# A change to a kernel

A Trainium2 kernel in Tile for eight cores. Each change is traced through the code before it is run; then its result is given, and at the end why.

## The inputs

From the reference program:

~~~python
D_MODEL = 1024
BATCH = 1
SEQ = 512
DEPTH = 2
N_MIXERS = 2
N_HGRN_LAYERS = (DEPTH + 1) // 2
N_DSA_LAYERS = DEPTH // 2
HGRN_EXPAND = 128
HGRN_HEADS = D_MODEL // HGRN_EXPAND
HGRN_DK = HGRN_EXPAND
HGRN_DV = D_MODEL // HGRN_HEADS
HGRN_CHUNK = 32
ATT_HEADS = 16
ATT_HEAD_DIM = D_MODEL // ATT_HEADS
ATT_KV_HEADS = 2
ATT_GROUP = ATT_HEADS // ATT_KV_HEADS
IDX_HEADS = 8
IDX_HEAD_DIM = 64
TOPK_MAX = 256
Q_BLOCK = 128
DSA_SPLITS = (ATT_HEADS * ATT_HEAD_DIM, ATT_KV_HEADS * ATT_HEAD_DIM, ATT_KV_HEADS * ATT_HEAD_DIM,
              IDX_HEADS * IDX_HEAD_DIM, IDX_HEAD_DIM, IDX_HEADS)
DSA_IN_WIDTH = sum(DSA_SPLITS)
REL_BUCKETS = 32
REL_MAX_DIST = 128
D_FF = 2816
CONV_WIDTH = 3
EPS = 1e-6
NEG_BIG = -1e30
TINY = 1e-30
kernel_name = "hybrid_hgrn2_dsa_convffn_trunk"
_drawn_inputs = setup_float32
def setup_float32(seed: int = 0) -> dict:
    key = jax.random.key(0)
    ks = jax.random.split(key, 16)
    D = D_MODEL
    def dense(k, shape, fan_in):
        return jax.random.normal(k, shape, jnp.float32) * fan_in ** -0.5
    return {
        "x": jax.random.normal(ks[0], (BATCH, SEQ, D), jnp.float32),
        "attn_norm": 1.0 + 0.05 * jax.random.normal(ks[1], (DEPTH, D), jnp.float32),
        "ffn_norm": 1.0 + 0.05 * jax.random.normal(ks[2], (DEPTH, D), jnp.float32),
        "hgrn_w_in": dense(ks[3], (N_HGRN_LAYERS, D, 4 * D), D),
        "hgrn_w_out": dense(ks[4], (N_HGRN_LAYERS, D, D), D),
        "hgrn_gate_norm": 1.0 + 0.05 * jax.random.normal(ks[5], (N_HGRN_LAYERS, HGRN_DV), jnp.float32),
        "hgrn_lower_bounds": 0.1 * jax.random.normal(ks[6], (N_HGRN_LAYERS, D), jnp.float32),
        "dsa_w_in": dense(ks[7], (N_DSA_LAYERS, D, DSA_IN_WIDTH), D),
        "dsa_w_out": dense(ks[8], (N_DSA_LAYERS, D, D), D),
        "rel_bias": 0.1 * jax.random.normal(ks[9], (REL_BUCKETS, ATT_HEADS), jnp.float32),
        "ffn_w_up": dense(ks[10], (DEPTH, D, 2 * D_FF), D),
        "ffn_conv_w": dense(ks[11], (DEPTH, CONV_WIDTH, 2 * D_FF), CONV_WIDTH),
        "ffn_conv_b": 0.01 * jax.random.normal(ks[12], (DEPTH, 2 * D_FF), jnp.float32),
        "ffn_w_down": dense(ks[13], (DEPTH, D_FF, D), D_FF),
        "final_norm": 1.0 + 0.05 * jax.random.normal(ks[14], (D,), jnp.float32),
    }
def setup_float32(seed=0):
    import zlib
    import numpy as np
    out = dict(_drawn_inputs(seed))
    spreads = {}
    factors = {'rel_bias': 5.201, 'ffn_conv_b': 4.448}
    for name, (base, spread) in spreads.items():
        noise = np.random.default_rng([zlib.crc32(name.encode()), seed]).standard_normal(out[name].shape)
        drawn = base * np.exp(spread * noise) if base else spread * noise
        out[name] = __import__('jax').numpy.asarray(drawn.astype(out[name].dtype))
    for name, factor in factors.items():
        out[name] = (out[name] * factor).astype(out[name].dtype)
    return out
def setup_inputs():
    return {k: jnp.asarray(v).astype(jnp.bfloat16) for k, v in setup_float32(0).items()}
~~~

## The kernel

This version passes the check below. Parts that the changes do not touch are left out, as marked.

~~~python
import math
from contextlib import ExitStack
import ml_dtypes
import numpy as np
import concourse.bass as bass
from concourse import mybir
BF = mybir.dt.bfloat16
F32 = mybir.dt.float32
ALU = mybir.AluOpType
ACTF = mybir.ActivationFunctionType
AX = mybir.AxisListType
EPS = 1e-6
LN_TINY = math.log(1e-30)
NEG_BIG = -1e30
REPLACED = -3e38
EXP_CAP = 40.0
WID = (128, 128, 96)
ON_DVE = ((0, 0), (0, 1), (1, 0))
ON_PE = ((1, 1), (2, 0), (2, 1))
ACT_LN_EXP = "natural_log_exp_and_others"
LEVELS = (64, 32, 16, 8)
C_IDENT, C_REV, C_STACK, C_DROP, C_DMASK, C_SUM, C_END = 0, 128, 256, 320, 576, 704, 704 + 7 * 128
def input_shard_spec():
    return {}
# ... lines 25 to 43 left out
    for half in range(2):
# ... lines 45 to 50 left out
    for half in LEVELS:
# ... lines 52 to 59 left out
def kernel(tc, ins, outs):
    nc = tc.nc
    with ExitStack() as st:
        _body(tc, nc, ins, outs[0], st)
def _body(tc, nc, ins, out, st):
    G = [list(range(8))]
    ve, sc, pe, gp, sy = nc.vector, nc.scalar, nc.tensor, nc.gpsimd, nc.sync
    SYNC = mybir.DependencyInfo(mybir.DependencyClass.Sync, mybir.DependencyReason.DATA)
    ORDER = mybir.DependencyInfo(mybir.DependencyClass.NoSync, mybir.DependencyReason.DATA)
    def after(inst, *earlier, info=SYNC):
        for e in earlier:
            tc.add_manual_dep(inst.ins, e.ins.name, info, reason="placed by hand")
        return inst
    def table(prev, silu):
        p = sc.preload_act_table(ACTF.Silu) if silu else sc.preload_act_table_set(ACT_LN_EXP)
        return after(p, prev, info=ORDER)
    cpool = st.enter_context(tc.sbuf_pool(name="const", bufs=1))
    spool = st.enter_context(tc.sbuf_pool(name="state", bufs=1))
    rpool = st.enter_context(tc.sbuf_pool(name="recv", bufs=1))
    wpool = st.enter_context(tc.sbuf_pool(name="wts", bufs=1))
    tpool = st.enter_context(tc.sbuf_pool(name="tmp", bufs=2))
    pp = st.enter_context(tc.psum_pool(name="ps", bufs=8))
    def bank(name):
        return pp.tile([128, 512], F32, name=name, tag="bank")
    def bank16(name):
        return pp.tile([128, 1024], BF, name=name, tag="bank")
    PE_ONLY = {mybir.EngineType.PE}
    zeros = cpool.tile([128, 512], BF, name="zeros")
    ve.memset(zeros[:], 0.0)
    def warm(n, *deps):
        p = bank("warm")
        for _ in range(n):
            after(pe.matmul(p[:], zeros[:, 0:128], zeros[:], start=True, stop=True), *deps)
    r_o = rpool.tile([128, 8, 64], BF, name="r_o")
    r_big = rpool.tile([128, 8192], BF, name="r_big")
    r_hn = [r_big[:, c * 2048:(c + 1) * 2048].rearrange("p (r k t) -> p r k t", r=8, k=4) for c in range(2)]
    r_fin = [r_big[0:64, c * 4096:(c + 1) * 4096].rearrange("p (r f) -> p r f", r=8) for c in range(2)]
    r_rs = rpool.tile([128, 8, 64], F32, name="r_rs")
    r_act = [rpool.tile([128, 8, 64], BF, name=f"r_act{j}") for j in range(3)]
    r_kv = rpool.tile([128, 3, 8, 64], BF, name="r_kv")
    r_ki = rpool.tile([128, 8, 64], BF, name="r_ki")
# ... lines 101 to 103 left out
    def gather(dst, src, pat):
        s = next(sem_i)
        inc = cc.remote_dma_broadcast_einops(dst, src, remote_sem=s, repeat=pat)
        cc.wait_inc(s, inc, acquire=[dst])
    def scatter(dst, src, pat):
        s = next(sem_i)
        inc = cc.remote_dma_broadcast_einops(dst, src, remote_sem=s, rearrange=pat)
        cc.wait_inc(s, inc, acquire=[dst])
# ... lines 112 to 116 left out
    ctab = cpool.tile([128, C_END], BF, name="ctab")
    ga_rows = cpool.tile([8, 128], BF, name="ga_rows")
    w_in = [hp.tile([128, 8, 128], BF, name=f"w_in{c}") for c in range(4)]
    xo = hp.tile([64, 1024], BF, name="xo")
    hnT = hp.tile([128, 4, 8, 128], BF, name="hnT")
    rs2 = [hp.tile([128, 2], F32, name=f"rs2_{p}") for p in range(2)]
    kz16 = hp.tile([128, 16, 32], BF, name="kz16")
    kz8 = hp.tile([128, 16, 2, 32], BF, name="kz8")
    oh = hp.tile([33, 576], BF, name="oh")
    strip = hp.tile([17, 576], BF, name="strip")
    apool_cm = tc.sbuf_pool(name="hgrn_a", bufs=1)
    ap_ = apool_cm.__enter__()
    xt = [ap_.tile([128, 1024], BF, name=f"xt{t}") for t in range(4)]
# ... lines 130 to 132 left out
        sc.dma_start(out=ga_rows[:], in_=ins["attn_norm"][0:1, :].rearrange("l (k c) -> (l k) c", c=128))
        sc.dma_start(out=ctab[:, 0:C_REV], in_=const_d[:, 0:C_REV])
        apid = sc.partition_id()
        sc.dma_start(out=w_in[1][:], in_=w_in_src[:, :, 1, bass.ds(apid, 1), :])
# ... lines 137 to 139 left out
        sy.dma_start(out=w_in[0][:], in_=w_in_src[:, :, 0, bass.ds(pid, 1), :])
        sy.dma_start(out=ctab[:, C_REV:C_END], in_=const_d[:, C_REV:C_END])
        for c in (2, 3):
            sy.dma_start(out=w_in[c][:], in_=w_in_src[:, :, c, bass.ds(pid, 1), :])
        sy.dma_start(out=xo[:], in_=x[bass.ds(pid * 64, 64), :])
# ... lines 145 to 150 left out
    eps_c = cpool.tile([128, 1], F32, name="eps_c")
    ve.memset(eps_c[:], EPS)
    ones_m = cpool.tile([128, 128], BF, name="ones_m")
    ve.memset(ones_m[:], 1.0 / 1024)
    ones_v = cpool.tile([128, 128], BF, name="ones_v")
    ve.memset(ones_v[:], 1.0 / 128)
    ones32 = cpool.tile([128, 128], F32, name="ones32")
# ... lines 158 to 165 left out
    ga = cpool.tile([128, 8], BF, name="ga")
# ... lines 167 to 169 left out
    def gain_in(c, eng):
        eng.tensor_tensor(w_in[c][:], w_in[c][:], ga[:].unsqueeze(2).to_broadcast([128, 8, 128]), ALU.mult)
    def turn_x(t):
        tp = bank16("tp")
        for k in range(8):
            pe.transpose(tp[:, k * 128:(k + 1) * 128], xt[t][:, k * 128:(k + 1) * 128], ident)
        tpv = tp[:].rearrange("p (k e) -> p k e", k=8)
        if t == 1:
            sc.copy(hnT[:, t, :, :], tpv)
        elif t == 3:
            ve.tensor_copy(hnT[:, t, 0:4, :], tpv[:, 0:4, :])
            sc.copy(hnT[:, t, 4:8, :], tpv[:, 4:8, :])
        else:
            ve.tensor_copy(hnT[:, t, :, :], tpv)
    def rms_x(t):
        junk = ap_.tile([128, 1024], BF, name="junk", tag="junk")
        ss = ap_.tile([128, 1], F32, name="ss", tag="ss", bufs=4)
        sc.activation(junk[:], xt[t][:], ACTF.Square, accum_out=ss[:])
        sc.activation(ss[:], ss[:], ACTF.Ln, bias=eps_c[:], scale=1.0 / 1024)
        sc.activation(rs2[t // 2][:, t % 2:t % 2 + 1], ss[:], ACTF.Exp, scale=-0.5)
    def proj_f(t):
        for k in range(8):
            pe.matmul(pf[t // 2][:, t % 2, :], hnT[:, t, k, :], w_in[1][:, k, :], start=(k == 0), stop=(k == 7),
                      skip_group_check=True)
# ... lines 194 to 211 left out
    gs = hp.tile([128, 512], F32, name="gs")
    lsg = hp.tile([128, 512], F32, name="lsg")
    rsb = hp.tile([128, 512], F32, name="rsb")
    qi = hp.tile([128, 512], BF, name="qi")
    qd = hp.tile([128, 512], BF, name="qd")
    kdg = hp.tile([128, 512], BF, name="kdg")
    kTs = hp.tile([128, 512], BF, name="kTs")
    qT = hp.tile([128, 512], BF, name="qT")
    i_sb = hp.tile([128, 4, 128], BF, name="i_sb")
    def log_sigmoid(na, src):
        ve.scalar_tensor_tensor(na[:], src[:], -1.0, src[:], ALU.mult, ALU.min)
        sc.activation(na[:], na[:], ACTF.Exp)
        sc.activation(na[:], na[:], ACTF.Ln, bias=1.0)
        ve.scalar_tensor_tensor(na[:], src[:], 0.0, na[:], ALU.min, ALU.subtract)
    def decay_chain(p):
        fs = hp.tile([128, 2, 128], F32, name="fs", tag="fs", bufs=2)
        ve.tensor_tensor(fs[:], pf[p], rs2[p][:].unsqueeze(2).to_broadcast([128, 2, 128]), ALU.mult)
        lr = hp.tile([128, 2, 128], F32, name=f"lr{p}", tag=f"lr{p}")
        log_sigmoid(lr, fs)
        hi = hp.tile([128, 2, 128], BF, name=f"hi{p}")
        ve.tensor_scalar(hi[:], lr[:], LN_TINY, None, ALU.max)
        lo = hp.tile([128, 2, 128], BF, name=f"lo{p}")
# ... lines 234 to 236 left out
        k_ = hp.tile([128, 2, 128], BF, name=f"kt{p}")
        ve.tensor_scalar(k_[:], sg[:], -1.0, 1.0, ALU.mult, ALU.add)
        A = [bank(f"args{n}").rearrange("p (m c e) -> p m c e", m=2, c=2) for n in range(3)]
# ... lines 240 to 250 left out
        ea = hp.tile([128, 2, 2, 128], BF, name=f"ea{p}")
        sc.activation(ea[:], A[0], ACTF.Exp)
        sc.copy(kTs[:, p * 256:(p + 1) * 256], kp[:, 0:256])
        aq = hp.tile([128, 256], F32, name="aq", tag="aq")
        ve.tensor_scalar(aq[:], A[2][:, 1, :, :], EXP_CAP, None, ALU.min)
        ak = hp.tile([128, 256], F32, name="ak", tag="ak")
        ve.tensor_scalar(ak[:], A[2][:, 1, :, :], -1.0, EXP_CAP, ALU.mult, ALU.min)
        eb = hp.tile([128, 2, 2, 128], BF, name=f"eb{p}")
        sc.activation(eb[:], A[1], ACTF.Exp)
        e2 = hp.tile([128, 2, 128], BF, name=f"e2{p}")
        sc.activation(e2[:].rearrange("p c e -> p (c e)"), suf[:, 0:256], ACTF.Exp)
        d_ = hp.tile([128, 2, 1], F32, name=f"dec{p}")
        sc.activation(d_[:], A[0][:, 0, :, 127:128], ACTF.Exp)
        ec = hp.tile([128, 2, 128], BF, name=f"ec{p}")
        sc.activation(ec[:], A[2][:, 0, :, :], ACTF.Exp)
        eq_ = hp.tile([128, 256], BF, name=f"eq{p}")
        sc.activation(eq_[:], aq[:], ACTF.Exp)
        ek_ = hp.tile([128, 256], BF, name=f"ek{p}")
        sc.activation(ek_[:], ak[:], ACTF.Exp)
        kd_ = hp.tile([128, 2, 128], BF, name=f"kd{p}")
# ... lines 271 to 273 left out
    def rs_broadcast():
        rdg = gs[:].rearrange("p (c e) -> p c e", c=4)
        for p in range(2):
            gp.tensor_tensor(rdg[:, 2 * p:2 * p + 2, :], ident.unsqueeze(1).to_broadcast([128, 2, 128]),
                             rs2[p][:].unsqueeze(2).to_broadcast([128, 2, 128]), ALU.mult)
        rb = bank("rb")
        pe.matmul(rb[:], ones32[:], gs[:], start=True, stop=True)
        sc.copy(rsb[:], rb[:])
    def proj(c):
        p = bank(f"proj{c}")
        for k in range(8):
            pe.matmul(p[:], w_in[c][:, k, :], hnT[:, :, k, :], start=(k == 0), stop=(k == 7))
        return p
# ... lines 287 to 302 left out
    q64 = hp.tile([128, 4, 64], BF, name="q64")
    k64 = hp.tile([128, 4, 64], BF, name="k64")
    q32 = hp.tile([128, 8, 32], BF, name="q32")
    k32 = hp.tile([128, 8, 32], BF, name="k32")
    q16 = hp.tile([128, 16, 16], BF, name="q16")
    q8 = hp.tile([128, 32, 8], BF, name="q8")
    LD, Lsb, Dsb = [], [], []
    def scores(p):
# ... lines 311 to 314 left out
        def halves(v, half):
            r = v.rearrange("p (n two e) -> p n two e", two=2, e=half)
            return r[:, :, 0, :], r[:, :, 1, :]
# ... lines 318 to 320 left out
        for half, e, qdst, kdst in ((64, ea[:, 1, :], q64, k64), (32, eb[:, 0, :], q32, k32),
                                    (16, eb[:, 1, :], q16, None), (8, ec, q8, None)):
# ... lines 323 to 357 left out
        ls = hp.tile([128, 2, 128], BF, name=f"Lsb{p}")
        sc.copy(ls[:].rearrange("p c e -> p (c e)"), ld[:, 0:256])
        ds = hp.tile([128, 2, 128], BF, name=f"Dsb{p}")
# ... lines 361 to 364 left out
    S = [None] + [hp.tile([128, 128], BF, name=f"S{c}") for c in (1, 2, 3)]
    sf = [None] + [hp.tile([128, 128], F32, name=f"sf{c}") for c in (1, 2)]
    def state(c):
        u = bank("u_ps")
        pe.matmul(u[:, 0:128], kd[(c - 1) // 2][:, (c - 1) % 2, :], i_sb[:, c - 1, :], start=True, stop=True)
        if c == 1:
            ve.tensor_copy(S[1][:], u[:, 0:128])
            sc.copy(sf[1][:], u[:, 0:128])
        else:
            d_ = dec[(c - 1) // 2][:, (c - 1) % 2, :]
            ve.scalar_tensor_tensor(S[c][:], sf[c - 1][:], d_, u[:, 0:128], ALU.mult, ALU.add)
            if c < 3:
                ve.scalar_tensor_tensor(sf[c][:], sf[c - 1][:], d_, u[:, 0:128], ALU.mult, ALU.add)
    oT = spool.tile([128, 512], BF, name="oT")
    def chunk_out(p):
# ... lines 380 to 387 left out
        osq = hp.tile([128, 256], BF, name=f"osq{p}")
        sc.activation(osq[:], o_ps[:, 0:256], ACTF.Square)
        ms = bank("ms_ps")
        pe.matmul(ms[:, 0:256], ones_v[:], osq[:], start=True, stop=True)
        return o_ps, ms
    def gate():
        ve.tensor_tensor(gs[:], pg[:], rsb[:], ALU.mult)
        log_sigmoid(lsg, gs)
    def finish(p, o_ps, ms):
        cols = slice(p * 256, (p + 1) * 256)
        og = hp.tile([128, 256], F32, name=f"og{p}", tag="fs", bufs=2)
        ve.scalar_tensor_tensor(og[:], o_ps[:, 0:256], g_gate, gs[:, cols], ALU.mult, ALU.mult)
        ln = hp.tile([128, 256], F32, name=f"ln{p}", tag=f"lr{p}")
        sc.activation(ln[:], ms[:, 0:256], ACTF.Ln, bias=eps_c[:])
        ve.scalar_tensor_tensor(ln[:], ln[:], -0.5, lsg[:, cols], ALU.mult, ALU.add)
        sc.activation(ln[:], ln[:], ACTF.Exp)
        ve.tensor_tensor(oT[:, cols], og[:], ln[:], ALU.mult)
    stage = cpool.tile([128, 128], BF, name="stage")
    gp.memset(stage[:], 0.0)
    cst = cpool.tile([16, 352], BF, name="cst")
    sy.dma_start(out=stage[40:41, :], in_=ins["hgrn_gate_norm"][:, :])
    sy.dma_start(out=stage[0:16, :], in_=ins["attn_norm"].rearrange("l (k c) -> (l k) c", c=128))
    sy.dma_start(out=stage[16:32, :], in_=ins["ffn_norm"].rearrange("l (k c) -> (l k) c", c=128))
    sy.dma_start(out=stage[32:40, :], in_=ins["final_norm"].rearrange("(k c) -> k c", c=128))
    cw = ins["ffn_conv_w"].rearrange("l k (u r c) -> (l k u) r c", u=2, r=8)
    cb = ins["ffn_conv_b"].rearrange("l (u r c) -> (l u) r c", u=2, r=8)
    sy.dma_start(out=cst[0:12, :], in_=cw[:, bass.ds(pid, 1), :])
    sy.dma_start(out=cst[12:16, :], in_=cb[:, bass.ds(pid, 1), :])
    onehot_d = nc.inline_tensor(_bucket_onehot(), name="bucket_onehot")
    sy.dma_start(out=oh[:], in_=onehot_d[:, bass.ds(pid * 64, 576)])
    relx = cpool.tile([33, 17], BF, name="relx")
    gp.memset(relx[:], 0.0)
    gp.memset(relx[32:33, 16:17], 1.0)
    sy.dma_start(out=relx[0:32, 0:16], in_=ins["rel_bias"][:, :])
    wo_h = wpool.tile([128, 8, 1024], BF, name="wo_h", tag="wo")
    wo_src = ins["hgrn_w_out"][0].rearrange("(h p) c -> p h c", p=128)
    sy.dma_start(out=wo_h[:], in_=wo_src)
    def load_up(l, *deps):
        w = wpool.tile([128, 8, 2, 352], BF, name="wup", tag="wup")
        src = ins["ffn_w_up"][l].rearrange("(k p) (u r c) -> p k u r c", p=128, u=2, r=8)
        for u in range(2):
            after(sy.dma_start(out=w[:, :, u, :], in_=src[:, :, u, bass.ds(pid, 1), :]), *deps)
        return w
    def new_down():
        return wpool.tile([128, 8, 3, 1024], BF, name="wd", tag="wd")
    def load_down(wd, l, parts, *deps):
        src = ins["ffn_w_down"][l].rearrange("(r c) n -> c r n", c=352)
        for j, h in parts:
            rs_ = slice(4 * h, 4 * h + 4)
            after(sy.dma_start(out=wd[0:WID[j], rs_, j, :], in_=src[j * 128:j * 128 + WID[j], rs_, :]), *deps)
    wup0 = load_up(0)
    wd0 = new_down()
    load_down(wd0, 0, ((0, 0), (0, 1), (1, 0)))
    prm = cpool.tile([128, 128], F32, name="prm")
    cprm = cpool.tile([128, 3, 16], F32, name="cprm")
    def turn_params():
        prm_ps = bank16("prm_ps")
        pe.transpose(prm_ps[:, 0:128], stage[:], ident)
        for j in range(3):
            pe.transpose(prm_ps[0:WID[j], 128 + j * 16:144 + j * 16], cst[:, j * 128:j * 128 + WID[j]],
                         ident[0:16, 0:16])
        sc.copy(prm[:], prm_ps[:, 0:128])
        for j in range(3):
            sc.copy(cprm[0:WID[j], j, :], prm_ps[0:WID[j], 128 + j * 16:144 + j * 16])
    g_attn = [prm[:, 0:8], prm[:, 8:16]]
    g_ffn = [prm[:, 16:24], prm[:, 24:32]]
    g_fin = prm[:, 32:40]
    g_gate = prm[:, 40:41]
    def conv_w(l, j, u, k):
        c = (l * 3 + k) * 2 + u
        return cprm[0:WID[j], j, c:c + 1]
    def conv_b(l, j, u):
        c = 12 + l * 2 + u
        return cprm[0:WID[j], j, c:c + 1]
    scores(0)
    pg = proj(3)
# ... lines 464 to 468 left out
    h0 = spool.tile([128, 512], F32, name="h0", tag="h", bufs=2)
    sc.copy(h0[:], h_ps[:, 0:512])
    for h in range(2):
        sp = bank("strip_ps")
        pe.matmul(sp[0:17, 0:288], relx[:], oh[:, h * 288:(h + 1) * 288], start=True, stop=True)
        sc.copy(strip[:, h * 288:(h + 1) * 288], sp[0:17, 0:288])
    state(1)
    state(2)
# ... lines 477 to 482 left out
    scatter(r_o[:], oT[:], "R p (S t) -> S p R t")
    warm(7)
    def conv_diag(l, *deps):
        cd = cpool.tile([128, len(ON_PE), 3, 128], BF, name=f"cdiag{l}")
        for n, (j, u) in enumerate(ON_PE):
            w = WID[j]
            for k in range(3):
                after(gp.tensor_scalar(cd[0:w, n, k, 0:w], ident[0:w, 0:w], conv_w(l, j, u, k), None, ALU.mult), *deps)
        return cd
    cdiag = [conv_diag(0)]
    hgrn_order.__exit__(None, None, None)
    strip_d = nc.dram_tensor("strip_d", [17, 576], BF)
    sy.dma_start(out=strip_d[:, :], in_=strip[:])
    def out_proj(w, rhs_tiles, h_in, name):
        p = bank(name)
        n = len(rhs_tiles)
        first = None
        for m in range(8):
            for k in range(n):
                i = pe.matmul(p[:, m * 64:(m + 1) * 64], w[:, k, m * 128:(m + 1) * 128], rhs_tiles[k],
                              start=(k == 0), stop=(k == n - 1))
                first = first or i
        warm(3)
        return add(h_in, p, name + "_h"), first
    def add(h_in, p, name):
        h = spool.tile([128, 512], F32, name=name, tag="h", bufs=2)
        for c in range(2):
            cols = slice(c * 256, (c + 1) * 256)
            ve.tensor_tensor(h[:, cols], h_in[:, cols], p[:, cols], ALU.add)
        return h
    def gained(h, gain, name):
        hg = spool.tile([128, 8, 64], BF, name=name)
        for c, eng in enumerate((gp, ve)):
            ks = slice(4 * c, 4 * c + 4)
            eng.tensor_tensor(hg[:, ks, :], h[:, c * 256:(c + 1) * 256].rearrange("p (k t) -> p k t", k=4),
                              gain[:, ks].unsqueeze(2).to_broadcast([128, 4, 64]), ALU.mult)
        return hg
    def rms(h, name):
        sq = tpool.tile([128, 512], BF, name="nsq", tag="nsq")
        for c in range(2):
            sc.activation(sq[:, c * 256:(c + 1) * 256], h[:, c * 256:(c + 1) * 256], ACTF.Square)
        ms = bank("nms")
        for k in range(8):
            pe.matmul(ms[:, 0:64], ones_m[:], sq[:, k * 64:(k + 1) * 64], start=(k == 0), stop=(k == 7))
        rs = spool.tile([128, 64], F32, name=name)
        sc.activation(rs[:], ms[:, 0:64], ACTF.Ln, bias=eps_c[:])
        i = sc.activation(rs[:], rs[:], ACTF.Exp, scale=-0.5)
        return rs, i
    def ffn(l, h_in, wup, wd, on_gather=None):
        hg = gained(h_in, g_ffn[l], f"ffn_hg{l}")
        for c in range(2):
            gather(r_hn[c], hg[:, 4 * c:4 * c + 4, :], "R p k t -> S p R k t")
        rs, last = rms(h_in, f"ffn_rs{l}")
        gather(r_rs[:], rs[:], "R p t -> S p R t")
        table(last, True)
        d_ps = bank(f"down{l}")
        rsf = r_rs[:].rearrange("p r t -> p (r t)")
        hs, cps = {}, {}
        def up_part(p, j, u, c):
            w = WID[j]
            first = None
            for k in range(4):
                i = pe.matmul(p[0:w, :], wup[:, 4 * c + k, u, j * 128:j * 128 + w], r_hn[c][:, :, k, :],
                              start=(c == 0 and k == 0), stop=(c == 1 and k == 3))
                first = first or i
            return first
        def up(j, u):
            p = bank(f"up{u}")
            for c in range(2):
                up_part(p, j, u, c)
            return p
        def scaled(j, u, p):
            w = WID[j]
            s = tpool.tile([128, 514], BF, name=f"hs{u}", tag=f"hs{u}")
            gp.memset(s[:, 0:2], 0.0)
            ve.tensor_tensor(s[0:w, 2:514], p[0:w, :], rsf[0:w, :], ALU.mult)
            hs[j, u] = s
        def tap(j, u):
            c = tpool.tile([128, 512], F32, name=f"conv{u}", tag=f"conv{u}", bufs=1)
            sc.activation(c[:], hs[j, u][:, 2:514], ACTF.Identity, bias=conv_b(l, j, u), scale=conv_w(l, j, u, 2))
            cps[j, u] = c
        def taps(j, u):
            for k in (1, 0):
                ve.scalar_tensor_tensor(cps[j, u][:], hs[j, u][:, k:k + 512], conv_w(l, j, u, k), cps[j, u][:],
                                        ALU.mult, ALU.add)
        def conv(j, u):
            w = WID[j]
            c = bank(f"conv{u}")
            for k in range(3):
                pe.matmul(c[0:w, :], cdiag[l][0:w, ON_PE.index((j, u)), k, 0:w], hs[j, u][0:w, k:k + 512],
                          start=(k == 0), stop=(k == 2))
            cps[j, u] = c
        gts = {}
        def gate(j):
            w = WID[j]
            gts[j] = tpool.tile([128, 512], BF, name="gt", tag="gt")
            bias = {} if (j, 0) in ON_DVE else {"bias": conv_b(l, j, 0)}
            return sc.activation(gts[j][0:w, :], cps[j, 0][0:w, :], ACTF.Silu, **bias)
        def act(j):
            w = WID[j]
            a = tpool.tile([128, 512], BF, name="act", tag="act")
            if w < 128:
                gp.memset(a[w:128, :], 0.0)
            c = cps[j, 1][0:w, :]
            if (j, 1) in ON_DVE:
                ve.tensor_tensor(a[0:w, :], c, gts[j][0:w, :], ALU.mult)
            else:
                ve.scalar_tensor_tensor(a[0:w, :], c, conv_b(l, j, 1), gts[j][0:w, :], ALU.add, ALU.mult)
            scatter(r_act[j][:], a[:], "R p (S t) -> S p R t")
        with tc.manual_schedule(engines={mybir.EngineType.PE, mybir.EngineType.DVE, mybir.EngineType.Activation}):
            warm(5, last)
            p00, p01 = bank("up0"), bank("up1")
            first = up_part(p00, 0, 0, 0)
            up_part(p01, 0, 1, 0)
            up_part(p00, 0, 0, 1)
            up_part(p01, 0, 1, 1)
            if on_gather:
                on_gather(first)
            scaled(0, 0, p00)
            tap(0, 0)
# ... lines 603 to 608 left out
            gate(0)
            act(0)
            tap(1, 0)
            p = up(1, 1)
# ... lines 613 to 617 left out
            gate(1)
            act(1)
            p = up(2, 1)
            conv(2, 0)
            scaled(2, 1, p)
            silu = gate(2)
            conv(2, 1)
            act(2)
            table(silu, False)
            first = True
            for j in range(3):
                w = WID[j]
                for r in range(8):
                    for m in range(8):
                        last = j == 2 and r == 7
                        pe.matmul(d_ps[:, m * 64:(m + 1) * 64], wd[0:w, r, j, m * 128:(m + 1) * 128],
                                  r_act[j][0:w, r, :], start=first, stop=last, skip_group_check=True)
                        first = False
            warm(3)
        return add(h_in, d_ps, f"h_ffn{l}")
    h1, first = out_proj(wo_h, [r_o[:, h, :] for h in range(8)], h0, "hgrn_out")
    load_down(wd0, 0, ((1, 1),), first)
    bpool_cm.__exit__(None, None, None)
    hpool_cm.__exit__(None, None, None)
    dpool_cm = tc.sbuf_pool(name="dsa", bufs=1, reuse_waits="tile")
    dp = dpool_cm.__enter__()
    bias_t = dp.tile([128, 16, 448], BF, name="bias_t")
    mask_t = dp.tile([128, 512], BF, name="mask_t")
    w_dsa = dp.tile([128, 8, 1864], BF, name="w_dsa")
    sy.dma_start(out=mask_t[:, 0:448], in_=bass.AP(strip_d, 16 * 576, [[1, 128], [1, 448]]))
    toep = [slice(128 * (3 - a), 128 * (3 - a) + 64) for a in range(4)]
    def load_dsa(first):
        load_down(wd0, 0, ((2, 0), (2, 1)), first)
        after(sy.dma_start(out=w_dsa[:, :, 1024:1864], in_=dsa_src[:, :, 1024:1864]), first)
        after(sy.dma_start(out=bias_t[:], in_=bass.AP(strip_d, 0, [[1, 128], [576, 16], [1, 448]])), first)
        cdiag.append(conv_diag(1, first))
    dsa_src = ins["dsa_w_in"][0].rearrange("(k p) c -> p k c", p=128)
    def load_q(first):
        after(sy.dma_start(out=w_dsa[:, :, 0:1024], in_=dsa_src[:, :, 0:1024]), first)
    h2 = ffn(0, h1, wup0, wd0, load_dsa)
    hn = gained(h2, g_attn[1], "dsa_hg")
    rsd, _ = rms(h2, "dsa_rs")
    def projT(p, col, lhs):
        for k in range(8):
            pe.matmul(p[:, col:col + 64], lhs(k), hn[:, k, :], start=(k == 0), stop=(k == 7))
    def projD(p, col, c0):
        for half in range(2):
            for k in range(8):
                pe.matmul(p[half * 64:half * 64 + 64, col:col + 64], w_dsa[:, k, c0:c0 + 64], hn[:, k, :],
                          start=(k == 0), stop=(k == 7), skip_group_check=True)
    ki_ps = bank("ki_ps")
    qi_ps = bank("qi_ps")
    kv_ps = bank("kv_ps")
    q_ps = bank("q_ps")
    sco = bank("sco")
    kim = dp.tile([128, 64], BF, name="kim")
    kvm = dp.tile([128, 3, 64], BF, name="kvm")
    qib = dp.tile([128, 4, 2, 64], BF, name="qib")
    gp.memset(qib[:].rearrange("p a b t -> p (a b t)"), 0.0)
    qbd = dp.tile([128, 8, 2, 64], BF, name="qbd")
    gp.memset(qbd[:].rearrange("p a b t -> p (a b t)"), 0.0)
    wsel = dp.tile([128, 4], F32, name="wsel")
    wdg = dp.tile([128, 4, 64], BF, name="wdg")
    with tc.manual_schedule(engines=PE_ONLY):
        projD(ki_ps, 0, 1792)
        ve.tensor_tensor(kim[:], ki_ps[:, 0:64], rsd[:], ALU.mult)
        gather(r_ki[:], kim[:], "R p t -> S p R t")
        for j in range(4):
            projT(qi_ps, j * 64, lambda k: w_dsa[:, k, 1280 + j * 128:1408 + j * 128])
        qiv = qi_ps[:, 0:256].rearrange("p (j t) -> p j t", j=4)
        for hh in range(2):
            hs_ = slice(hh * 64, hh * 64 + 64)
            ve.tensor_tensor(qib[hs_, :, hh, :], qiv[hs_], rsd[hs_].unsqueeze(1).to_broadcast([64, 4, 64]), ALU.mult)
        for half in range(2):
            for k in range(8):
                pe.matmul(ki_ps[half * 64:half * 64 + 64, 64:72], hn[:, k, :], w_dsa[:, k, 1856:1864],
                          start=(k == 0), stop=(k == 7), skip_group_check=True)
        wv = ki_ps[:, 64:72].rearrange("p (j hh) -> p j hh", hh=2)
        for hh in range(2):
            ve.tensor_scalar(wsel[hh * 64:hh * 64 + 64, :], wv[hh * 64:hh * 64 + 64, :, hh],
                             8 ** -0.5 * 64 ** -0.5, None, ALU.mult)
        ve.tensor_tensor(wdg[:], stack.unsqueeze(1).to_broadcast([128, 4, 64]),
                         wsel[:].unsqueeze(2).to_broadcast([128, 4, 64]), ALU.mult)
        pe.matmul(sco[:, 0:256], zeros[:, 0:128], zeros[:, 0:256], start=True, stop=False, skip_group_check=True)
        for a in range(4):
            pe.matmul(sco[a // 2 * 64:a // 2 * 64 + 64, a % 2 * 128:a % 2 * 128 + 128], mask_t[:, toep[a]], rev,
                      start=False, stop=False, skip_group_check=True)
        dts = []
        for j in range(4):
            dt = bank("dots")
            i = pe.matmul(dt[:], qib[:, j, :, :], r_ki[:], start=True, stop=True)
            if j == 0:
                load_q(i)
            dts.append(dt)
        for j in range(4):
            rl = dp.tile([128, 512], BF, name=f"rl{j}", tag=f"PT0{j}")
            if j % 2:
                ve.tensor_scalar(rl[:], dts[j][:], 0.0, None, ALU.max)
            else:
                sc.activation(rl[:], dts[j][:], ACTF.Relu)
            for hh in range(2):
                pe.matmul(sco[hh * 64:hh * 64 + 64, 0:256], wdg[:, j, :], rl[:, hh * 256:(hh + 1) * 256],
                          start=False, stop=(j == 3), skip_group_check=True)
        projD(kv_ps, 0, 1024)
        projD(kv_ps, 64, 1088)
        projT(kv_ps, 128, lambda k: w_dsa[:, k, 1152:1280])
        ve.tensor_tensor(kvm[:], kv_ps[:, 0:192].rearrange("p (a t) -> p a t", a=3),
                         rsd[:].unsqueeze(1).to_broadcast([128, 3, 64]), ALU.mult)
        gather(r_kv[:], kvm[:], "R p a t -> S p a R t")
        for g in range(8):
            projT(q_ps, g * 64, lambda k: w_dsa[:, k, g * 128:(g + 1) * 128])
        vs_ps = bank16("vs_ps")
        for s in range(4):
            i = pe.transpose(vs_ps[:, s * 128:(s + 1) * 128], r_kv[:, 2, 2 * s:2 * s + 2, :], ident)
            if s == 0:
                have_kv = i
    vs = dp.tile([128, 4, 2, 128], BF, name="vs")
    gp.memset(vs[:].rearrange("p a v e -> p (a v e)"), 1.0)
    for kv in range(2):
        sc.copy(vs[:, :, kv, kv * 64:kv * 64 + 64],
                vs_ps[:, 0:512].rearrange("p (a e) -> p a e", a=4)[:, :, kv * 64:kv * 64 + 64])
    qv = q_ps[:].rearrange("p (g t) -> p g t", g=8)
    for kv in range(2):
        hs_ = slice(kv * 64, kv * 64 + 64)
        ve.scalar_tensor_tensor(qbd[hs_, :, kv, :], qv[hs_], 0.125, rsd[hs_].unsqueeze(1).to_broadcast([64, 8, 64]),
                                ALU.mult, ALU.mult)
    wo_d = wpool.tile([128, 8, 1024], BF, name="wo_d", tag="wo")
    for kv in range(2):
        after(sy.dma_start(out=wo_d[kv * 64:kv * 64 + 64, :, :],
                           in_=ins["dsa_w_out"][0].rearrange("(v g d) c -> v d g c", v=2, g=8)[kv]), have_kv)
    wup1 = load_up(1, have_kv)
    wd1 = new_down()
    load_down(wd1, 1, [(j, h) for j in range(3) for h in range(2)], have_kv)
    PT = [[dp.tile([128, 512], BF, name=f"PT{kv}{a}", tag=f"PT{kv}{a}") for a in range(4)] for kv in range(2)]
    range_ = dp.tile([128, 16], F32, name="range")
    junk = tpool.tile([128, 512], BF, name="junk_l", tag="nsq")
    for kv in range(2):
        for a in range(4):
            n = 4 * kv + a
            lt = bank("lt")
            pe.matmul(lt[:], r_kv[:, kv, 2 * a:2 * a + 2, :], qbd[:, 4 * kv:4 * kv + 4, :, :], start=True, stop=False)
            pe.matmul(lt[:], rev, bias_t[:, 8 * kv:8 * kv + 8, toep[a]], start=False, stop=True)
            sc.activation(PT[kv][a][:], lt[:], ACTF.Exp, accum_out=range_[:, n:n + 1])
            sc.activation(junk[:], lt[:], ACTF.Exp, scale=-1.0, accum_out=range_[:, 8 + n:9 + n])
    in_range = dp.tile([128, 16], BF, name="in_range")
    gp.tensor_scalar(in_range[:], range_[:], 1e30, None, ALU.is_lt)
    bad_ps = bank("bad_ps")
    pe.matmul(bad_ps[0:1, 0:16], ones_v[:, 0:1], in_range[:], start=True, stop=True)
    bad_j = dp.tile([1, 16], F32, name="bad_j")
    bad = dp.tile([1, 1], F32, name="bad")
    sc.activation(bad_j[:], bad_ps[0:1, 0:16], ACTF.Identity, scale=-1.0, bias=1.0, accum_out=bad[:])
    n_sel = 128
    lists = dp.tile([128, 2, n_sel + 1], F32, name="lists")
    gp.memset(lists[:, :, 0:1], -REPLACED)
    work = dp.tile([128, 256], F32, name="work")
    s_ = sco[:, 0:256]
    left = s_
    for it in range(n_sel // 8):
        m8 = lists[:, 0, 1 + it * 8:9 + it * 8]
        near_end = ve.max(m8, left)
        if it < n_sel // 8 - 1:
            ve.match_replace(work[:], m8, left, REPLACED)
            left = work[:]
    for half in range(2):
        other = slice(64 - half * 64, 128 - half * 64)
        ve.tensor_copy(lists[half * 64:half * 64 + 64, 1, 1:], lists[other, 0, 1:])
    mins = dp.tile([128, n_sel + 1], F32, name="mins")
    ve.tensor_tensor(mins[:], lists[:, 0, :], lists[:, 1, ::-1], ALU.min)
    thr = dp.tile([128, 1], F32, name="thr")
    ve.tensor_reduce(thr[:], mins[:], AX.X, ALU.max)
    tie = dp.tile([128, 256], F32, name="tie")
    ve.tensor_scalar(tie[:], s_, thr[:], None, ALU.is_equal)
    cnt = dp.tile([128, 2], F32, name="cnt")
    gp.memset(cnt[:], 0.0)
    cj = dp.tile([128, 2, n_sel + 1], BF, name="cj")
    lo, up = slice(0, 64), slice(64, 128)
    ve.tensor_scalar(cj[lo], lists[lo], thr[lo], None, ALU.is_gt, ALU.add, accum_out=cnt[lo, 0:1])
    ve.tensor_scalar(cj[up, 0, :], lists[up, 0, :], thr[up], None, ALU.is_gt, ALU.add, accum_out=cnt[up, 0:1])
    ve.tensor_scalar(cj[up, 1, :], lists[up, 1, :], thr[up], None, ALU.is_ge, ALU.add, accum_out=cnt[up, 1:2])
    taken = dp.tile([128, 1], F32, name="taken")
    ve.tensor_tensor(taken[:], cnt[:, 0:1], cnt[:, 1:2], ALU.add)
    run = dp.tile([128, 256], F32, name="run")
    ve.tensor_tensor_scan(run[:], tie[:], tie[:], taken[:], ALU.add, ALU.max)
    ve.scalar_tensor_tensor(tie[:], run[:], n_sel + 2.5, tie[:], ALU.is_gt, ALU.mult)
    drop = dp.tile([128, 256], BF, name="drop")
    ve.scalar_tensor_tensor(drop[:], s_, thr[:], tie[:], ALU.is_lt, ALU.max)
    aT = dp.tile([128, 8, 64], BF, name="aT")
    rbs = tpool.tile([128, 512], F32, name="rbs", tag="conv0", bufs=1)
    def weighted(kv):
        av = bank("av")
        for a in range(4):
            pe.matmul(av[:], vs[:, a, kv, :], PT[kv][a][:], start=(a == 0), stop=(a == 3))
        return av
    def divided(kv, av):
        half = slice(kv * 64, kv * 64 + 64)
        sums_ = slice(64 - kv * 64, 128 - kv * 64)
        sc.activation(rbs[half, :], av[sums_, :], ACTF.Ln)
        sc.activation(rbs[half, :], rbs[half, :], ACTF.Exp, scale=-1.0)
        ve.tensor_tensor(aT[half].rearrange("p g t -> p (g t)"), av[half, :], rbs[half, :], ALU.mult)
    keep_ps = bank("keep_ps")
    keep = dp.tile([128, 4, 64], BF, name="keep")
    with tc.manual_schedule(engines={mybir.EngineType.PE, mybir.EngineType.DVE, mybir.EngineType.Activation}):
        pe.matmul(keep_ps[:, 0:256], rev, mask_t[:].rearrange("p (b y) -> p b y", b=4)[:, :, 0:64], start=True,
                  stop=False, skip_group_check=True)
        warm(14, near_end)
        for a in range(4):
            pe.matmul(keep_ps[:, (3 - a) * 64:(4 - a) * 64], drop[:, a % 2 * 128:a % 2 * 128 + 128],
                      ident[:, a // 2 * 64:a // 2 * 64 + 64], start=False, stop=True, skip_group_check=True)
        warm(3)
        ve.tensor_scalar(keep[:].rearrange("p a t -> p (a t)"), keep_ps[:, 0:256], 0.0, None, ALU.is_equal)
        for kv, a in ((1, 2), (0, 0), (0, 1), (0, 2), (0, 3), (1, 0), (1, 1), (1, 3)):
            p_ = PT[kv][a][:].rearrange("p (h t) -> p h t", t=64)
            (gp if kv and a > 1 else ve).tensor_tensor(p_, p_, keep[:, 3 - a, :].unsqueeze(1).to_broadcast([128, 8, 64]),
                                                       ALU.mult)
        avs = [weighted(kv) for kv in range(2)]
        for kv in range(2):
            divided(kv, avs[kv])
        flag = nc.values_load(bad[:].bitcast(mybir.dt.int32),
                              engines=[mybir.EngineType.PE, mybir.EngineType.DVE, mybir.EngineType.Activation])
    with tc.If(flag != 0):
        for g in range(8):
            lg = bank("lg")
            pe.matmul(lg[:], qbd[:, g, :, :], r_kv[:, g // 4, :, :], start=True, stop=False, skip_group_check=True)
            for half in range(2):
                for a in range(4):
                    for t_ in (bias_t[:, 2 * g + half, toep[a]], mask_t[:, toep[a]]):
                        pe.matmul(lg[half * 64:half * 64 + 64, a * 128:a * 128 + 128], t_, rev, start=False,
                                  stop=False, skip_group_check=True)
            for half in range(2):
                pe.matmul(lg[:, half * 256:half * 256 + 256], dropped[:, half, :], drop[:], start=False, stop=True,
                          skip_group_check=True)
            nm = tpool.tile([128, 1], F32, name="nm", tag="nm")
            ve.tensor_reduce(nm[:], lg[:], AX.X, ALU.max, negate=True)
            P = tpool.tile([128, 512], BF, name="P", tag="P")
            sc.activation(P[:], lg[:], ACTF.Exp, bias=nm[:])
            pt = bank16("pt")
            for a in range(4):
                pe.transpose(pt[:, a * 128:(a + 1) * 128], P[:, a * 128:(a + 1) * 128], ident)
                ve.tensor_copy(PT[g // 4][a][:, g % 4 * 128:g % 4 * 128 + 128], pt[:, a * 128:(a + 1) * 128])
        for kv in range(2):
            divided(kv, weighted(kv))
    h3, _ = out_proj(wo_d, [aT[:, g, :] for g in range(8)], h2, "dsa_out")
    dpool_cm.__exit__(None, None, None)
    h4 = ffn(1, h3, wup1, wd1)
    hf = gained(h4, g_fin, "fin_hg")
    sq = tpool.tile([128, 512], BF, name="nsq", tag="nsq")
    for c in range(2):
        sc.activation(sq[:, c * 256:(c + 1) * 256], h4[:, c * 256:(c + 1) * 256], ACTF.Square)
    ms = bank("fms")
    f_ps = bank16("f_ps")
    with tc.manual_schedule(engines=PE_ONLY):
        for k in range(8):
            pe.matmul(ms[0:64, 0:1], sq[:, k * 64:(k + 1) * 64], ones_m[:, 0:1], start=(k == 0), stop=(k == 7))
        for k in range(8):
            pe.transpose(f_ps[0:64, k * 128:(k + 1) * 128], hf[:, k, :], ident)
    rf = tpool.tile([64, 1], F32, name="rf", tag="rf")
    sc.activation(rf[:], ms[0:64, 0:1], ACTF.Ln, bias=eps_c[0:64])
    sc.activation(rf[:], rf[:], ACTF.Exp, scale=-0.5)
    fin = [spool.tile([64, 512], BF, name=f"fin{c}") for c in range(2)]
    ve.tensor_scalar(fin[0][:], f_ps[0:64, 0:512], rf[:], None, ALU.mult)
    sc.activation(fin[1][:], f_ps[0:64, 512:1024], ACTF.Copy, scale=rf[:])
    for c in range(2):
        gather(r_fin[c], fin[c][:], "R p f -> S p R f")
    for c in range(2):
        sy.dma_start(out=out[0, :, c * 512:(c + 1) * 512].rearrange("(r p) f -> p r f", r=8), in_=r_fin[c])
~~~

## The check

Each version is built for the chip and then run in the instruction-level simulator with its race detector on. The run must end, and the outputs must be finite and agree with the reference within bounds. A version can fail by a data race, a semaphore race, a deadlock, NaN or inf, wrong values, a read of memory that it has not written, or a refusal by the build. The simulator fills memory that was never written with NaN and refuses most reads of bytes that still belong to an earlier tile. Tile gives a tile its slot at its first write; tiles of one tag take their slots in the order in which the code first writes them, while other ready work may be reordered; a deadlock over slots is found when the kernel is built.

## Change 1, to the kernel above

~~~diff
--- before.py
+++ after.py
@@ -493,6 +493,14 @@
     hgrn_order.__exit__(None, None, None)
     strip_d = nc.dram_tensor("strip_d", [17, 576], BF)
     sy.dma_start(out=strip_d[:, :], in_=strip[:])
+    def out_proj_ps(w, rhs_tiles, name, ms, p=None):
+        p = p or bank(name)
+        n = len(rhs_tiles)
+        for m in ms:
+            for k in range(n):
+                pe.matmul(p[:, m * 64:(m + 1) * 64], w[:, k, m * 128:(m + 1) * 128], rhs_tiles[k],
+                          start=(k == 0), stop=(k == n - 1))
+        return p
     def out_proj(w, rhs_tiles, h_in, name):
         p = bank(name)
         n = len(rhs_tiles)
@@ -528,7 +536,7 @@
         sc.activation(rs[:], ms[:, 0:64], ACTF.Ln, bias=eps_c[:])
         i = sc.activation(rs[:], rs[:], ACTF.Exp, scale=-0.5)
         return rs, i
-    def ffn(l, h_in, wup, wd, on_gather=None):
+    def ffn(l, h_in, wup, wd, on_gather=None, on_sent=None):
         hg = gained(h_in, g_ffn[l], f"ffn_hg{l}")
         for c in range(2):
             gather(r_hn[c], hg[:, 4 * c:4 * c + 4, :], "R p k t -> S p R k t")
@@ -585,10 +593,11 @@
                 gp.memset(a[w:128, :], 0.0)
             c = cps[j, 1][0:w, :]
             if (j, 1) in ON_DVE:
-                ve.tensor_tensor(a[0:w, :], c, gts[j][0:w, :], ALU.mult)
+                last = ve.tensor_tensor(a[0:w, :], c, gts[j][0:w, :], ALU.mult)
             else:
-                ve.scalar_tensor_tensor(a[0:w, :], c, conv_b(l, j, 1), gts[j][0:w, :], ALU.add, ALU.mult)
+                last = ve.scalar_tensor_tensor(a[0:w, :], c, conv_b(l, j, 1), gts[j][0:w, :], ALU.add, ALU.mult)
             scatter(r_act[j][:], a[:], "R p (S t) -> S p R t")
+            return last
         with tc.manual_schedule(engines={mybir.EngineType.PE, mybir.EngineType.DVE, mybir.EngineType.Activation}):
             warm(5, last)
             p00, p01 = bank("up0"), bank("up1")
@@ -622,7 +631,9 @@
             scaled(2, 1, p)
             silu = gate(2)
             conv(2, 1)
-            act(2)
+            last = act(2)
+            if on_sent:
+                on_sent(last)
             table(silu, False)
             first = True
             for j in range(3):
@@ -649,18 +660,21 @@
     def load_dsa(first):
         load_down(wd0, 0, ((2, 0), (2, 1)), first)
         after(sy.dma_start(out=w_dsa[:, :, 1024:1864], in_=dsa_src[:, :, 1024:1864]), first)
-        after(sy.dma_start(out=bias_t[:], in_=bass.AP(strip_d, 0, [[1, 128], [576, 16], [1, 448]])), first)
         cdiag.append(conv_diag(1, first))
     dsa_src = ins["dsa_w_in"][0].rearrange("(k p) c -> p k c", p=128)
-    def load_q(first):
-        after(sy.dma_start(out=w_dsa[:, :, 0:1024], in_=dsa_src[:, :, 0:1024]), first)
-    h2 = ffn(0, h1, wup0, wd0, load_dsa)
+    def load_bias(kv, *deps):
+        after(sy.dma_start(out=bias_t[:, 8 * kv:8 * kv + 8, :],
+                           in_=bass.AP(strip_d, 8 * kv * 576, [[1, 128], [576, 8], [1, 448]])), *deps)
+    def load_q(last):
+        after(sy.dma_start(out=w_dsa[:, :, 0:1024], in_=dsa_src[:, :, 0:1024]), last)
+        load_bias(0, last)
+    h2 = ffn(0, h1, wup0, wd0, load_dsa, load_q)
     hn = gained(h2, g_attn[1], "dsa_hg")
     rsd, _ = rms(h2, "dsa_rs")
-    def projT(p, col, lhs):
+    def projT(p, col, lhs, hn):
         for k in range(8):
             pe.matmul(p[:, col:col + 64], lhs(k), hn[:, k, :], start=(k == 0), stop=(k == 7))
-    def projD(p, col, c0):
+    def projD(p, col, c0, hn):
         for half in range(2):
             for k in range(8):
                 pe.matmul(p[half * 64:half * 64 + 64, col:col + 64], w_dsa[:, k, c0:c0 + 64], hn[:, k, :],
@@ -679,11 +693,13 @@
     wsel = dp.tile([128, 4], F32, name="wsel")
     wdg = dp.tile([128, 4, 64], BF, name="wdg")
     with tc.manual_schedule(engines=PE_ONLY):
-        projD(ki_ps, 0, 1792)
+        projD(ki_ps, 0, 1792, hn)
         ve.tensor_tensor(kim[:], ki_ps[:, 0:64], rsd[:], ALU.mult)
         gather(r_ki[:], kim[:], "R p t -> S p R t")
+        hs_n = spool.tile([128, 8, 64], BF, name="dsa_hn")
+        gp.tensor_tensor(hs_n[:], hn[:], rsd[:].unsqueeze(1).to_broadcast([128, 8, 64]), ALU.mult)
         for j in range(4):
-            projT(qi_ps, j * 64, lambda k: w_dsa[:, k, 1280 + j * 128:1408 + j * 128])
+            projT(qi_ps, j * 64, lambda k: w_dsa[:, k, 1280 + j * 128:1408 + j * 128], hn)
         qiv = qi_ps[:, 0:256].rearrange("p (j t) -> p j t", j=4)
         for hh in range(2):
             hs_ = slice(hh * 64, hh * 64 + 64)
@@ -705,9 +721,7 @@
         dts = []
         for j in range(4):
             dt = bank("dots")
-            i = pe.matmul(dt[:], qib[:, j, :, :], r_ki[:], start=True, stop=True)
-            if j == 0:
-                load_q(i)
+            pe.matmul(dt[:], qib[:, j, :, :], r_ki[:], start=True, stop=True)
             dts.append(dt)
         for j in range(4):
             rl = dp.tile([128, 512], BF, name=f"rl{j}", tag=f"PT0{j}")
@@ -718,14 +732,13 @@
             for hh in range(2):
                 pe.matmul(sco[hh * 64:hh * 64 + 64, 0:256], wdg[:, j, :], rl[:, hh * 256:(hh + 1) * 256],
                           start=False, stop=(j == 3), skip_group_check=True)
-        projD(kv_ps, 0, 1024)
-        projD(kv_ps, 64, 1088)
-        projT(kv_ps, 128, lambda k: w_dsa[:, k, 1152:1280])
-        ve.tensor_tensor(kvm[:], kv_ps[:, 0:192].rearrange("p (a t) -> p a t", a=3),
-                         rsd[:].unsqueeze(1).to_broadcast([128, 3, 64]), ALU.mult)
+        projD(kv_ps, 0, 1024, hs_n)
+        projD(kv_ps, 64, 1088, hs_n)
+        projT(kv_ps, 128, lambda k: w_dsa[:, k, 1152:1280], hs_n)
+        sc.copy(kvm[:].rearrange("p a t -> p (a t)"), kv_ps[:, 0:192])
         gather(r_kv[:], kvm[:], "R p a t -> S p a R t")
         for g in range(8):
-            projT(q_ps, g * 64, lambda k: w_dsa[:, k, g * 128:(g + 1) * 128])
+            projT(q_ps, g * 64, lambda k: w_dsa[:, k, g * 128:(g + 1) * 128], hs_n)
         vs_ps = bank16("vs_ps")
         for s in range(4):
             i = pe.transpose(vs_ps[:, s * 128:(s + 1) * 128], r_kv[:, 2, 2 * s:2 * s + 2, :], ident)
@@ -739,8 +752,8 @@
     qv = q_ps[:].rearrange("p (g t) -> p g t", g=8)
     for kv in range(2):
         hs_ = slice(kv * 64, kv * 64 + 64)
-        ve.scalar_tensor_tensor(qbd[hs_, :, kv, :], qv[hs_], 0.125, rsd[hs_].unsqueeze(1).to_broadcast([64, 8, 64]),
-                                ALU.mult, ALU.mult)
+        sc.activation(qbd[hs_, :, kv, :], qv[hs_], ACTF.Copy, scale=0.125)
+    load_bias(1, have_kv)
     wo_d = wpool.tile([128, 8, 1024], BF, name="wo_d", tag="wo")
     for kv in range(2):
         after(sy.dma_start(out=wo_d[kv * 64:kv * 64 + 64, :, :],
@@ -749,8 +762,7 @@
     wd1 = new_down()
     load_down(wd1, 1, [(j, h) for j in range(3) for h in range(2)], have_kv)
     PT = [[dp.tile([128, 512], BF, name=f"PT{kv}{a}", tag=f"PT{kv}{a}") for a in range(4)] for kv in range(2)]
-    range_ = dp.tile([128, 16], F32, name="range")
-    junk = tpool.tile([128, 512], BF, name="junk_l", tag="nsq")
+    range_ = dp.tile([128, 9], F32, name="range")
     for kv in range(2):
         for a in range(4):
             n = 4 * kv + a
@@ -758,20 +770,13 @@
             pe.matmul(lt[:], r_kv[:, kv, 2 * a:2 * a + 2, :], qbd[:, 4 * kv:4 * kv + 4, :, :], start=True, stop=False)
             pe.matmul(lt[:], rev, bias_t[:, 8 * kv:8 * kv + 8, toep[a]], start=False, stop=True)
             sc.activation(PT[kv][a][:], lt[:], ACTF.Exp, accum_out=range_[:, n:n + 1])
-            sc.activation(junk[:], lt[:], ACTF.Exp, scale=-1.0, accum_out=range_[:, 8 + n:9 + n])
-    in_range = dp.tile([128, 16], BF, name="in_range")
-    gp.tensor_scalar(in_range[:], range_[:], 1e30, None, ALU.is_lt)
-    bad_ps = bank("bad_ps")
-    pe.matmul(bad_ps[0:1, 0:16], ones_v[:, 0:1], in_range[:], start=True, stop=True)
-    bad_j = dp.tile([1, 16], F32, name="bad_j")
-    bad = dp.tile([1, 1], F32, name="bad")
-    sc.activation(bad_j[:], bad_ps[0:1, 0:16], ACTF.Identity, scale=-1.0, bias=1.0, accum_out=bad[:])
     n_sel = 128
     lists = dp.tile([128, 2, n_sel + 1], F32, name="lists")
     gp.memset(lists[:, :, 0:1], -REPLACED)
     work = dp.tile([128, 256], F32, name="work")
-    s_ = sco[:, 0:256]
-    left = s_
+    s_ = dp.tile([128, 256], F32, name="s_")
+    sc.copy(s_[:], sco[:, 0:256])
+    left = sco[:, 0:256]
     for it in range(n_sel // 8):
         m8 = lists[:, 0, 1 + it * 8:9 + it * 8]
         near_end = ve.max(m8, left)
@@ -786,7 +791,7 @@
     thr = dp.tile([128, 1], F32, name="thr")
     ve.tensor_reduce(thr[:], mins[:], AX.X, ALU.max)
     tie = dp.tile([128, 256], F32, name="tie")
-    ve.tensor_scalar(tie[:], s_, thr[:], None, ALU.is_equal)
+    ve.tensor_scalar(tie[:], s_[:], thr[:], None, ALU.is_equal)
     cnt = dp.tile([128, 2], F32, name="cnt")
     gp.memset(cnt[:], 0.0)
     cj = dp.tile([128, 2, n_sel + 1], BF, name="cj")
@@ -800,7 +805,7 @@
     ve.tensor_tensor_scan(run[:], tie[:], tie[:], taken[:], ALU.add, ALU.max)
     ve.scalar_tensor_tensor(tie[:], run[:], n_sel + 2.5, tie[:], ALU.is_gt, ALU.mult)
     drop = dp.tile([128, 256], BF, name="drop")
-    ve.scalar_tensor_tensor(drop[:], s_, thr[:], tie[:], ALU.is_lt, ALU.max)
+    ve.scalar_tensor_tensor(drop[:], s_[:], thr[:], tie[:], ALU.is_lt, ALU.max)
     aT = dp.tile([128, 8, 64], BF, name="aT")
     rbs = tpool.tile([128, 512], F32, name="rbs", tag="conv0", bufs=1)
     def weighted(kv):
@@ -812,14 +817,14 @@
         half = slice(kv * 64, kv * 64 + 64)
         sums_ = slice(64 - kv * 64, 128 - kv * 64)
         sc.activation(rbs[half, :], av[sums_, :], ACTF.Ln)
-        sc.activation(rbs[half, :], rbs[half, :], ACTF.Exp, scale=-1.0)
+        sc.activation(rbs[half, :], rbs[half, :], ACTF.Exp, scale=-1.0, accum_out=range_[half, 8:9])
         ve.tensor_tensor(aT[half].rearrange("p g t -> p (g t)"), av[half, :], rbs[half, :], ALU.mult)
     keep_ps = bank("keep_ps")
     keep = dp.tile([128, 4, 64], BF, name="keep")
     with tc.manual_schedule(engines={mybir.EngineType.PE, mybir.EngineType.DVE, mybir.EngineType.Activation}):
         pe.matmul(keep_ps[:, 0:256], rev, mask_t[:].rearrange("p (b y) -> p b y", b=4)[:, :, 0:64], start=True,
                   stop=False, skip_group_check=True)
-        warm(14, near_end)
+        warm(12, near_end)
         for a in range(4):
             pe.matmul(keep_ps[:, (3 - a) * 64:(4 - a) * 64], drop[:, a % 2 * 128:a % 2 * 128 + 128],
                       ident[:, a // 2 * 64:a // 2 * 64 + 64], start=False, stop=True, skip_group_check=True)
@@ -832,8 +837,19 @@
         avs = [weighted(kv) for kv in range(2)]
         for kv in range(2):
             divided(kv, avs[kv])
+        in_range = dp.tile([128, 9], BF, name="in_range")
+        ve.tensor_scalar(in_range[:], range_[:], 1e25, None, ALU.is_lt)
+        d_out = out_proj_ps(wo_d, [aT[:, g, :] for g in range(8)], "dsa_out", range(5))
+        bad_ps = bank("bad_ps")
+        pe.matmul(bad_ps[0:1, 0:9], ones_v[:, 0:1], in_range[:], start=True, stop=True)
+        bad_j = dp.tile([1, 9], F32, name="bad_j")
+        bad = dp.tile([1, 1], F32, name="bad")
+        sc.activation(bad_j[:], bad_ps[0:1, 0:9], ACTF.Identity, scale=-1.0, bias=1.0, accum_out=bad[:])
+        out_proj_ps(wo_d, [aT[:, g, :] for g in range(8)], "dsa_out", range(5, 8), d_out)
+        warm(3)
         flag = nc.values_load(bad[:].bitcast(mybir.dt.int32),
                               engines=[mybir.EngineType.PE, mybir.EngineType.DVE, mybir.EngineType.Activation])
+        h3 = add(h2, d_out, "dsa_out_h")
     with tc.If(flag != 0):
         for g in range(8):
             lg = bank("lg")
@@ -856,7 +872,8 @@
                 ve.tensor_copy(PT[g // 4][a][:, g % 4 * 128:g % 4 * 128 + 128], pt[:, a * 128:(a + 1) * 128])
         for kv in range(2):
             divided(kv, weighted(kv))
-    h3, _ = out_proj(wo_d, [aT[:, g, :] for g in range(8)], h2, "dsa_out")
+        ve.tensor_tensor(h3[:], h2[:], out_proj_ps(wo_d, [aT[:, g, :] for g in range(8)], "dsa_out2", range(8))[:],
+                         ALU.add)
     dpool_cm.__exit__(None, None, None)
     h4 = ffn(1, h3, wup1, wd1)
     hf = gained(h4, g_fin, "fin_hg")
~~~

### Trace

1. The diff, hunk by hunk.
 - `out_proj_ps` is added: matmuls into one bank for chosen `m`, optional `p`.
 - `ffn` gains `on_sent`; `act` returns its DVE instruction; `on_sent(last)` is called after `act(2)`.
 - The `bias_t` load is split by `kv`. `load_q` and half 0 wait on `act(2)` of layer 0; half 1 waits on `have_kv`.
 - `projT`/`projD` take `hn`. The new `hs_n` (pool "state", [128,8,64] BF) is written by `gp`.
 - `kvm` and `qbd` are now written by ScalarE without `rsd`.
 - `range_` shrinks to 9 columns. The negative Exp, its junk tile and the early flag block go.
 - `s_` becomes an SBUF tile [128,256] F32 in `dp`.
 - `divided` writes `range_[half, 8:9]`; warm becomes 12.
 - Flag, output projection and `h3` move before the `If`; the `If` rewrites `h3`.

2. `load_bias` addresses. Half 1 starts at 8*576 = 4608. Its last element is 4608 + 127 + 7*576 + 447 = 9214, inside 17*576 = 9792. Half 0 ends at 4606. The destinations are `bias_t[:, 0:8]` and `[:, 8:16]`, which the logits matmuls read as `8 * kv:8 * kv + 8`. Every byte that is read has a writer.

3. Can the later SP waits close a cycle? `load_q` waits for `act(2)`. That needs `wup0`, the gathers and the `up` banks, none of which needs `w_dsa[:, :, 0:1024]` or `bias_t`. The layer-0 down weights are requested in `load_dsa`, called earlier from `on_gather(first)`. Half 1 waits on `have_kv`, a transpose of `r_kv`, which precedes the first logits matmul and needs no bias. No cycle appears.

4. `hs_n`. `gp.tensor_tensor(hs_n[:], hn[:], rsd...)` has all operands in SBUF, so GpSimd's lack of PSUM access does not matter. Its first readers are `projD(kv_ps, 0, 1024, hs_n)` and the projections after it. The factor `rsd` is per token, so scaling before the projection is algebraically the same; only one more bf16 rounding enters. Index scores keep `hn` with the old scaling, so selection is unchanged. `kvm` and `qbd` therefore correctly drop `rsd`, and 0.125 stays.

5. `s_` and the bank of `sco`. `sc.copy(s_[:], sco[:, 0:256])` and `ve.max(m8, left)` both read one bank from two engines. The Trainium skill says two engines on one bank and quadrant collide even as two reads. Both accesses name the same tile, and Tile serializes same-bank pairs of two engines within a tensor, so they are ordered. In trip 0 DVE reads `sco` and writes `work`; trips 1 to 15 use `work`; `s_` is read later by `tie` and `drop`.

6. The flag. Columns 0 to 7 of `range_` come from the eight Exp instructions; column 8 comes from both halves of `divided`. All 9 are written before `in_range`. With normal data each column of ones times 1/128 sums to 1, `-1 + 1` is +0, and nine zeros add to zero bits. An underflowed sum gives a huge reciprocal total and fails `is_lt` 1e25. The removed negative Exp is thereby replaced for the denominators.

7. PSUM slots and groups. The manual block writes keep, warm, warm, av, av, `d_out`, `bad_ps`, warm: eight tiles on eight slots. Earlier ones drain before `d_out` can start, since `aT` needs both `divided` calls. `d_out` is filled for `m` 0 to 4, then 5 to 7. Each `m` finishes its group before the next `start`, and a start clears bits, not data. `p or bank(name)` returns `d_out` if a tile is truthy, as an ordinary object is.

8. `h3`. `add` writes it in the tag "h" slot left by `h1`, while `h2` holds the other. The `If` reads `h2` and overwrites all of `h3`; `ffn(1)` reads afterwards. The DVE instruction has one PSUM input. This closes.

9. Space: does 2 KiB per partition still fit? Bytes, with tiles padded to 32:
 - const: 1024 + 3200 + 256 + 32 + 256 + 256 + 512 + 32 + 256 + 704 + 64 + 512 + 192 + 2304 + 2304 = 11904.
 - state: oT 1024, h 4096, three gained tiles (two ffn, dsa) 3072, three rs 768, fin_hg 1024, fin 2048, `hs_n` 1024 = 13056.
 - recv: 1024 + 16384 + 2048 + 3072 + 3072 + 1024 = 26624.
 - wts: 16384 + 11264 + 49152 = 76800.
 - tmp: nsq 2048, hs 4224, conv 4096, gt 2048, act 2048, P 2048, nm and rf 128 = 16640.
 - Together 145024.

10. Pool "dsa": bias 14336, mask 1024, w_dsa 29824, kim 128, kvm 384, qib 1024, qbd 2048, wsel 32, wdg 512, PT 8192 (rl shares), vs 2048, range 64, in_range 32, bad_j 64, bad 32, lists 1056, work 1024, mins 544, thr 32, tie 1024, cnt 32, cj 544, taken 32, run 1024, drop 512, aT 1024, keep 512, `s_` 1024 = 68128.

11. The total is 213152. The Trainium skill's SBUF page gives 224 KiB active less 16 KiB of scratch, about 208 KiB = 212992. The sum is 160 bytes over. Before the change it was 2048 less, 211104, which fits. The removed `junk` saved nothing, for it shared tag "nsq", and `range_` still pads to 64. Left-out lines could only add persistent tiles. Without padding the sum would be about 212552 and fit, so the result hangs on the padding rule and on the exact limit.

12. Weighing. Dataflow, banks, flag and ordering all close. The single finding is the space total, which the build would meet first, on every schedule. A refusal for lack of SBUF in pool "dsa" is forecast, with real doubt because the margin is 160 bytes against an approximate limit. Should it fit, a pass is expected; the riskiest access is then ScalarE's read of `sco` beside DVE's, closed by Tile's ordering on that bank.

Verdict before the run: the build refuses it (chance of passing: 45 in 100).

### Result

The version was refused by the build.

~~~text
ValueError: Not enough space for pool "dsa" with 66.53125 kb per partition, max_allocated=0 in MemoryType.SB. There was 66.21875 kb per partition left
Pool allocated at kernel.py:766
~~~

## Trying a fix

Steps 10 and 11 found it: pool "dsa" at 66.53125 kb is step 10's 68128 bytes, and 66.21875 kb, or 67808, was left. The shortfall is 320 bytes, step 11's 160 plus likely left-out tiles. `tie` can take dead `work`'s 1024 bytes, keeping both added tiles.

~~~diff
--- before.py
+++ after.py
@@ -774,5 +774,5 @@
     lists = dp.tile([128, 2, n_sel + 1], F32, name="lists")
     gp.memset(lists[:, :, 0:1], -REPLACED)
-    work = dp.tile([128, 256], F32, name="work")
+    work = dp.tile([128, 256], F32, name="work", tag="work")
     s_ = dp.tile([128, 256], F32, name="s_")
     sc.copy(s_[:], sco[:, 0:256])
@@ -791,5 +791,5 @@
     thr = dp.tile([128, 1], F32, name="thr")
     ve.tensor_reduce(thr[:], mins[:], AX.X, ALU.max)
-    tie = dp.tile([128, 256], F32, name="tie")
+    tie = dp.tile([128, 256], F32, name="tie", tag="work")
     ve.tensor_scalar(tie[:], s_[:], thr[:], None, ALU.is_equal)
     cnt = dp.tile([128, 2], F32, name="cnt")
~~~

Pool "dsa" falls to 67104 bytes, 704 below the space left. `tie` is first written after `thr`, which depends through `mins` and `lists` on the last `ve.max` that reads `work`, so the shared slot closes no cycle. The remaining risk is what the refusal hid: the moved flag, the `If` that rewrites `h3`, the extra rounding in `hs_n`. The traced order supports all three, so a pass is likely. Chance of passing: 80 in 100.

The patched version passed the check.

The pass confirms that the pools now fit and that the refusal hid no second fault that the check sees; on a chip it was not run. The patch cures the fault for the check: "dsa" needs 1024 bytes less. It gives up no part of the change and adds no order, as `thr` already puts `tie` after `work`. Left-out tiles are only a guess for the further 160 bytes; the exact limit could also hold them.

## Why change 1 failed

The deciding rule comes from the message: an open pool must fit in the SBUF per partition that the other open pools leave. `s_` adds 1024 bytes to "dsa", and `hs_n` adds 1024 to "state", which stays open and so lowers what is left. Before the change 1728 bytes were spare, and that alone protected these lines.

On a chip. The build refuses this version, so no program exists and nothing reaches a chip.

The trace in hindsight. The forecast of a refusal was right, for the right cause; steps 9 to 11 decided it. Step 12's further expectation, a pass once the pools fit, was borne out by the patched version.

Step 11's "The sum is 160 bytes over" is right for the printed tiles against 212992 bytes, but the real shortfall is 320. The printed tiles outside "dsa" do sum to 145024; the other 160 bytes lie in left-out lines or in the exact limit, which step 11 left open. Slightly off in step 11: "about 212552"; removing the padding saves 572, giving 212580. Too small in step 12: "the margin is 160 bytes".

False in step 1: "Flag, output projection and `h3` move before the `If`"; the flag load already stood there. Too broad in step 3: "The layer-0 down weights are requested in `load_dsa`"; it requests only the parts (2, 0) and (2, 1), and the others are requested earlier.

The result settles the padding doubt, since the message's size for "dsa" is the padded sum. The patched version keeps every other line of the change.

To carry over. When a change adds whole tiles to nearly full SBUF pools, sum all open pools with each tile padded to 32 bytes and each tag counted once per buffer. Credit a deleted or narrowed tile only if its tag disappears or the padded size of the tag's largest tile shrinks.
